# A change to a kernel

A Trainium2 kernel in raw Bass. Each change is traced through the code before it is run; then its result is given, and at the end why.

## The inputs

From the reference program:

~~~python
D_MODEL = 1024
BATCH = 1
SEQ = 256
DEPTH = 2
N_META = 16
BLOCK = 128
MLA_HEADS = 4
Q_LORA = 256
KV_LORA = 256
QK_NOPE = 128
QK_ROPE = 64
QK_HEAD = QK_NOPE + QK_ROPE
V_HEAD = 128
MLA_WIDTH = MLA_HEADS * V_HEAD
RET_HEADS = 4
RET_HEAD = 128
RET_WIDTH = RET_HEADS * RET_HEAD
MIX_WIDTH = MLA_WIDTH + RET_WIDTH
IN_SIZES = (Q_LORA, KV_LORA, QK_ROPE, RET_WIDTH, RET_WIDTH, RET_WIDTH, RET_WIDTH)
N_IN = sum(IN_SIZES)
D_FF = -(-(8 * D_MODEL) // (3 * 256)) * 256
ROPE_BASE = 10000.0
EPS = 1e-6
NEG_INF = -1e30
GRID_W = 64
CTX_LEN = 256
N_MIXERS = 3
N_POOL_LAYERS = len(range(0, DEPTH, N_MIXERS))
N_DIFF_LAYERS = len(range(1, DEPTH, N_MIXERS))
N_NAT_LAYERS = len(range(2, DEPTH, N_MIXERS))
D_FF_2 = ((8 * D_MODEL // 3 + 255) // 256) * 256
N_MOD = 9
POOL_WINDOWS = (2, 4, 8, 16)
POOL_GROUPS = len(POOL_WINDOWS)
POOL_GW = D_MODEL // POOL_GROUPS
DIFF_HEADS = 8
DIFF_HD = D_MODEL // DIFF_HEADS // 2
NAT_HEADS = 16
NAT_HD = D_MODEL // NAT_HEADS
def setup_inputs(seed=0):
    out = dict(first_inputs(seed))
    for name, value in second_inputs(seed + 1).items():
        if name != "x":
            out[name + "_2"] = value
    return out
def setup_inputs(seed=0):
    import zlib
    import numpy as np
    out = dict(_drawn_inputs(seed))
    spreads = {}
    factors = {'q_a_norm_g': 4.433,
     'q_norm_g': 4.878,
     'k_norm_g': 4.316,
     'mla_out_norm_g': 3.22,
     'ret_norm_g': 5.916,
     'ret_norm_b': 5.604,
     'ffn_norm_g': 3.307,
     'ada_b_2': 6.915,
     'pool_scale_2': 23.113,
     'diff_lam_2': 6.103,
     'diff_subln_g_2': 200.0,
     'ctx_2': 3.047,
     'norm_g_2': 4.728,
     'ffn_w_in_2': 2.729,
     'ffn_w_out_2': 2.731}
    for name, (base, spread) in spreads.items():
        noise = np.random.default_rng([zlib.crc32(name.encode()), seed]).standard_normal(out[name].shape)
        drawn = base * np.exp(spread * noise) if base else spread * noise
        out[name] = __import__('jax').numpy.asarray(drawn.astype(out[name].dtype))
    for name, factor in factors.items():
        out[name] = (out[name] * factor).astype(out[name].dtype)
    return out
~~~

## The kernel

This version passes the check below. Parts that the changes do not touch are left out, as marked.

~~~python
from contextlib import ExitStack
import numpy as np
import concourse.bass as bass
from concourse import mybir
F32 = mybir.dt.float32
F32R = mybir.dt.float32r
ALU = mybir.AluOpType
ACT = mybir.ActivationFunctionType
AX = mybir.AxisListType
P = 128
D = 1024
KT = D // P
DEPTH = 2
N_META, SEQ, CTX = 16, 256, 256
T1 = N_META + SEQ
T2 = SEQ + CTX
TALL = N_META + T2
HEADS = 4
LORA_T = 2
ROPE = 64
QK_HEAD = 192
FF_T = 22
FF_A, FF_B = 12, 10
N_MOD = 9
MOD_T = N_MOD * KT
DHEADS = 8
# ... lines 27 to 37 left out
S_LAT, S_RQ, S_RK, S_RV, S_MIX, S_OUT, S_FFN1 = 0, 2, 4, 6, 8, 14, 18
MIX_TILES = (16, 16, 12, 8, 8, 8)
# ... lines 40 to 46 left out
S_QKV = S_F4 + FFN_SLOTS
S_WO = S_QKV + 12
# ... lines 49 to 55 stand in the diff
C_BAND = C_DEC + HEADS * T1
C_EPS = C_BAND + 8 * BAND
NC_ = C_EPS + 2
M_NORM, M_LAT, M_Q, M_K, M_RET, M_MLA, NCOL = 0, 16, 22, 34, 46, 58, 70
def constant_tables():
    t = np.zeros((P, NC_), np.float32)
    t[:, C_ID:C_ID + P] = np.eye(P)
# ... lines 63 to 85 stand in the diff
    n = np.arange(SEQ)
    axis = np.where((i % DHD < DHD // 2)[:, None], (n // GRID_W)[None, :], (n % GRID_W)[None, :])
    rope(C_CD, C_SD, axis, DHD // 2, i % 16)
    for h in range(HEADS):
        g = np.log(1.0 - 2.0 ** (-5.0 - h))
        diff = np.arange(T1)[None, :] - i[:, None]
# ... lines 92 to 102 left out
def build(nc, dram, out):
    ctx = ExitStack()
    with ctx:
        def sb(name, shape, dt=F32, where=ctx, align=32):
            return where.enter_context(nc.sbuf_tensor(name, shape, dt, align_bytes=align))
        def sem(name):
            return ctx.enter_context(nc.semaphore(name))
# ... lines 110 to 116 left out
        sqb = sb("sqb", [P, 4, T2])
        tn = sb("tn", [P, 2, T2])
# ... lines 119 to 123 left out
        tab = sb("tab", [P, NC_])
# ... lines 125 to 140 left out
        with ExitStack() as mix1:
            lat = sb("lat", [P, 4, T1], F32, mix1)
            zq = sb("zq", [P, HEADS, T1], F32, mix1)
            zk = sb("zk", [P, HEADS, T1], F32, mix1)
            zv = sb("zv", [P, HEADS, T1], F32, mix1)
            sgz = sb("sgz", [P, HEADS, T1], F32, mix1)
            kpe = sb("kpe", [P, T1], F32, mix1)
            krp = sb("krp", [P, HEADS, T1], F32, mix1)
            qf = sb("qf", [P, 6, T1], F32, mix1)
# ... lines 150 to 152 left out
            ret_p = sb("ret_p", [P, 2, RET_COLS], F32, mix1)
            ksq = sb("ksq", [P, 4, T1], F32, mix1)
# ... lines 155 to 161 stand in the diff
                ret_flat[:, 0:HEADS * 144].rearrange("p (h n) -> p h n", n=144), zk]
        ksq_flat, zv_flat, sqb_flat = (x[:, :, :].rearrange("p a n -> p (a n)") for x in (ksq, zv, sqb))
        turned = [[sqb_flat[:, 1024:1088]], [sqb_flat[:, 0:512], sqb_flat[:, 512:1024]],
                  [ksq_flat[:, 0:512], zv_flat[:, 0:512], zv_flat[:, 512:1024]]]
        mo = [qf[:, :, :].rearrange("p a n -> p (a n)")[:, 512 * q:512 * (q + 1)] for q in range(3)]
# ... lines 167 to 169 left out
        with ExitStack() as mix3:
            dq = sb("dq", [P, DHEADS, SEQ], F32, mix3)
            dk = sb("dk", [P, DHEADS, T2], F32, mix3)
            dvn = sb("dvn", [P, 4, D], F32, mix3)
            dp = sb("dp", [P, 2, 2, T2], F32, mix3)
            dat = sb("dat", [P, 2, 4, P], F32, mix3)
            dy = sb("dy", [P, T2], F32, mix3)
            dsm = sb("dsm", [P, 6, 32], F32, mix3)
# ... lines 178 to 184 stand in the diff
        mbt = ctx.enter_context(nc.psum_tensor("mbt", [P, 4, 512], F32))
        mb = [mbt[:, i, :] for i in range(4)]
        tab_in, vec_in, tok_in = sem("tab_in"), sem("vec_in"), [sem("tok_in0"), sem("tok_in1")]
        raw_in = [sem("raw_in0"), sem("raw_in1")]
        hi_ready, lo_ready, slot_done, evac_done = sem("hi_ready"), sem("lo_ready"), sem("slot_done"), sem("evac_done")
# ... lines 190 to 207 left out
        qk_sq, q_col, k_col, q_mean, k_mean, q_rcol, k_rcol, k_row, qr_gain = (sem(n) for n in (
            "qk_sq", "q_col", "k_col", "q_mean", "k_mean", "q_rcol", "k_rcol", "k_row", "qr_gain"))
# ... lines 210 to 213 left out
            "mla_s", "mla_ss", "mla_mean", "mla_rcol", "mla_f", "mla_y", "scale_ready"))
# ... lines 215 to 221 stand in the diff
        std_ready, ret_v = sem("std_ready"), sem("ret_v")
# ... lines 223 to 240 left out
        def col(t, c):
            return t[:, c:c + 1]
        def done_at(s):
            return s + 3
# ... lines 245 to 275 left out
        def ada_phases():
            r, turns = {}, [0, 0]
            for f, (it, per) in ADA.items():
                for ph, ((n, final), p) in enumerate(zip(per, PAIRS)):
                    r[f, ph] = (it, n, final, tuple(turns))
                    for count, times in ((n, p - 1), (final, 1)):
                        it += count * times
                        for t in range(count):
                            turns[t % 2] += times
            assert it == DEPTH * MOD_T
            return r
# ... lines 287 to 294 stand in the diff
        MO = [mb[2], mb[0], mb[3]]
# ... lines 296 to 311 left out
        def wait_evac(e, L, i):
            if i in LAST_TILE:
                e.wait_ge(evac_done, done_at(slot_base(L) + LAST_TILE[i]))
            else:
# ... lines 316 to 327 stand in the diff
        M_O = 16
        def k_slot(p):
            return S_QKV + 4 + 2 * p
        def v_slot(p):
# ... lines 332 to 339 stand in the diff
            return S_QKV + 5 + u // 2
        block = ctx.enter_context(nc.Block())
        @block.sync
        def _(sp):
            for k in range(0, KT, KT // 2):
                sp.dma_start(R[:, k:k + KT // 2, 0:T1], dram["tok"][:, k:k + KT // 2, :]).then_inc(tok_in[k // 4], 16)
            sp.dma_start(vec1[:, :], dram["vec1"]).then_inc(vec_in, 16)
            sp.dma_start(tab[:, 0:C_CM], dram["tab"][:, 0:C_CM]).then_inc(tab_in, 16)
            def load(p, b, src, tiles):
                sp.wait_ge(lo_ready, free_at(2 * p + b))
                sp.dma_start(raw[b][:, 0:tiles, :], src).then_inc(raw_in[b], 16)
# ... lines 351 to 355 left out
            def ffn(p0, f):
                half = [FF_A // 2, KT // 2, FF_B // 2, KT // 2]
# ... lines 358 to 364 left out
            for L in range(DEPTH):
                pl = L * (L1_SLOTS // 2)
                for b in range(2):
                    load(pl, b, dram["win"][L, b], SIDE_T)
                if L == 0:
                    sp.dma_start(tab[:, C_CM:NC_], dram["tab"][:, C_CM:NC_]).then_inc(rest_in, 16)
# ... lines 371 to 373 left out
                if L == 0:
                    sp.dma_start(cond[:, :, :], dram["cond"]).then_inc(cond_in, 16)
                    sp.dma_start(lamv[:, :, :], dram["lam"]).then_inc(cond_in, 16)
                    sp.dma_start(vec2[:, :], dram["vec2"]).then_inc(cond_in, 16)
                    sp.dma_start(R[:, :, T1:TALL], dram["ctx"]).then_inc(ctx_in, 16)
                load(pl + 4, 0, dram["mixa"][L], MIX_TILES[0])
# ... lines 380 to 387 stand in the diff
                ffn(pl + S_FFN1 // 2, L)
            ffn(S_F2 // 2, 2)
            for b in range(2):
                load(S_POOL // 2, b, dram["pool"][b], KT)
# ... lines 392 to 400 left out
            for k in range(0, KT, 2):
                sp.wait_ge(out_ready, k // 2 + 1)
                sp.dma_start(out[:, k:k + 2, :], R[:, k:k + 2, N_META:T1]).then_inc(out_done, 16)
            sp.wait_ge(out_done, 4 * 16)
        @block.gpsimd
        def _(pool):
            nc.gpsimd.memset(mhalf[:, :], -0.5).then_inc(half_ready, 1)
            pool.wait_ge(half_ready, 1)
            def load_ada(f):
                for ph in range(4):
                    it, n, final, _ = PHASES[f, ph]
                    if n == 4 and (f, ph) == (2, 0):
                        pool.wait_ge(ada_used, it + 2)
                    def pair(i, count):
                        for r in range(count):
                            pool.wait_ge(ada_used, it + i * n + r + (2 if n == 1 else 1))
                            nc.gpsimd.dma_start(ada_w[r % 2][:, :], dram["ada"][it + i * n + r]).then_inc(ada_in[r % 2], 16)
# ... lines 418 to 427 left out
                nc.gpsimd.tensor_tensor(rcol[:, c:c + cols], mcol[:, c:c + cols], mhalf[:, 0:cols], ALU.pow).then_inc(done, 1)
# ... lines 429 to 435 stand in the diff
                nc.gpsimd.tensor_tensor(ra[:, k % 2, :], tile, tab[:, cc:cc + n], ALU.mult).then_inc(rot_c, 1)
            def context_sum(ks):
                pool.wait_ge(ctx_in, 16)
                sq = tn[:, :, T2 - P:T2]
                for k in ks:
# ... lines 441 to 449 left out
                    nc.gpsimd.tensor_tensor(total, total, sq, ALU.add).then_inc(cs_sum, 1)
            for L in range(DEPTH):
                base = L * L1_SLOTS
# ... lines 453 to 457 left out
                for k in range(8):
                    s = (S_RQ if k < 4 else S_RK) + (k % 4) // 2
                    rope(L * ROPES1, k, rope1(k), T1, rot_a, lambda e, s=s: e.wait_ge(evac_done, done_at(base + s)))
                rope(L * ROPES1, 8, rope1(8), T1, rot_a, lambda e: e.wait_ge(kpe_ready, L + 1))
                for k in (9, 10):
                    rope(L * ROPES1, k, rope1(k), T1, rot_a, lambda e, k=k: e.wait_ge(qr_gain, L * 2 + k - 8))
# ... lines 464 to 493 left out
            def d_rotations(ks):
                for k in ks:
                    rope(DEPTH * ROPES1, k, rope2(k), SEQ, drot_a, lambda e, k=k: e.wait_ge(evac_done, done_at(rope2_slot(k))))
# ... lines 497 to 508 left out
        def _(pe):
# ... lines 510 to 584 left out
            def gemm_part(b, hi, lo, c, ks, ready, r0, done=False):
                a = slice(c * SEQ, (c + 1) * SEQ)
                for k in ks:
                    pe.wait_ge(ready, r0 + k + 1)
# ... lines 589 to 623 left out
            def gemm_first(p, b, kt, mt, hi, lo, n, ready, r0, order=None, part=(True, True)):
# ... lines 625 to 628 left out
                for i, k in enumerate(order):
                    first, final = part[0] and i == 0, part[1] and i == len(order) - 1
                    pe.wait_ge(ready, r0 + i + 1)
# ... lines 632 to 639 left out
            def gemm(p, b, kt, mt, hi, lo, n, ready=None, r0=0, early=None, thin=None, between=None):
                s = 2 * p + b
                if ready is not None:
                    pe.wait_ge(ready, r0 + kt - 2)
# ... lines 644 to 648 left out
                for m in range(mt):
# ... lines 650 to 654 left out
                    for k in range(kt):
                        if ready is not None and m == 0 and k >= kt - 2:
                            pe.wait_ge(ready, r0 + k + 1)
# ... lines 658 to 668 left out
            def ffn(p0, f, xi, n, after, before=None):
                hi, lo = xn(0, n)
                mh, ml = mid(n)
                for half, (up, cnt) in enumerate(((FF_A // 2, FF_A), (FF_B // 2, FF_B))):
# ... lines 673 to 697 left out
                    with pe.Fori(0, KT // 2 - halved) as i:
                        for b in range(2):
                            gemm(p0 + i, b, cnt, 1, mh, ml, n, mid_ready, f * FF_T + (0 if half == 0 else FF_A))
                    p0 = p0 + KT // 2
                    if halved:
                        for b in range(2):
# ... lines 704 to 715 stand in the diff
                norm(2 * L)
# ... lines 717 to 725 stand in the diff
                            o, z = VT[j][0:tn_, h * P:(h + 1) * P], zv[:, h, t0:t0 + tn_]
                            if r:
                                last = nc.tensor.transpose(o, z, ident)
                            else:
                                last = mm(o, z, tab[:, C_CENTRE:C_CENTRE + P], start=True, stop=True)
                        last.then_inc(vt_ready, 1)
                def tile_gemm(i, j0, kt, hi, lo, ks=None, thin=None):
                    ks = ks or range(kt)
                    s = slot_base(L) + (sum(i > t for t in LAST_TILE))
                    if ks[0] == 0:
                        pe.wait_ge(lo_ready, done_at(s))
                        if i < 2:
                            pe.wait_ge(evac_done, done_at(base + S_RV))
# ... lines 739 to 763 left out
                pe.wait_ge(evac_done, done_at(base + 1))
                gemm(pl + 1, 1, KT, 2, hi, lo, T1, thin=lat_thin)
# ... lines 766 to 774 stand in the diff
                    for m in range(2):
                        tile_gemm(T_KV + 2 * h + m, j0 + m * LORA_T, LORA_T, lambda k: cn_hi[:, LORA_T + k, :],
                                  lambda k: cn_lo[:, LORA_T + k, :])
                def r_scores(h):
                    pe.wait_ge(rope_done, L * ROPES1 + 4 + h + 1)
# ... lines 780 to 787 left out
                def r_pv(h):
# ... lines 789 to 791 left out
                    else:
                        pe.wait_ge(evac_done, done_at(base + S_RV + 1))
# ... lines 794 to 814 left out
                def r_thin(k):
                    for i in range(2 * k - 4, 2 * k - 2) if k >= 2 else ():
                        t0 = TT1[i // HEADS][0]
                        last = mm(RO[0][:, i:i + 1], sqb[:, i % HEADS, t0:t0 + P], ones[:, 0:1], start=True, stop=True)
                        if i == 11:
                            last.then_inc(ret_col, 1)
# ... lines 821 to 834 stand in the diff
                pe.wait_ge(lat_ready, L * 4 + 4)
                kv_gemm(0, 4)
                r_pv(0)
                kv_gemm(1, 8)
# ... lines 839 to 850 stand in the diff
                pe.wait_ge(qk_sq, L * 19 + 19)
# ... lines 852 to 902 left out
                pe.wait_ge(rope_done, L * ROPES1 + 11)
# ... lines 904 to 1044 left out
            ffn(S_F3 // 2, 3, 6, T2, 6, 7)
            ffn(S_F4 // 2, 4, 7, T2, 7, 8)
            hq, lq = xn(0, SEQ)
# ... lines 1048 to 1063 stand in the diff
                    o = gp[0][m][:, 0:T2]
                    j = m * KT + k
# ... lines 1066 to 1085 left out
            def wo_part(j, ms):
                s = S_WO + j
                if ms[0] == 0:
                    pe.wait_ge(lo_ready, done_at(s))
# ... lines 1090 to 1096 stand in the diff
                    if j == 3 and m == 7:
# ... lines 1098 to 1112 left out
            def d_scores(u):
                h, q = DUNITS[u]
                pe.wait_ge(rope_done, r0 + DHEADS + h + 1)
# ... lines 1116 to 1143 left out
                    last = nc.tensor.transpose(mb[2][:, i * P:(i + 1) * P], dy[:, i * P:(i + 1) * P], ident)
                last.then_inc(o_turn, 1)
# ... lines 1146 to 1156 stand in the diff
            v_part(0, 3)
            for u in range(UNITS):
# ... lines 1159 to 1162 left out
                if p < 4:
                    if i < 2:
# ... lines 1165 to 1172 stand in the diff
                if u >= 4 and i == 0:
                    o_turned(u // 4 - 1)
# ... lines 1175 to 1189 left out
        def _(act):
# ... lines 1191 to 1195 left out
            def square(ni, m, s, side):
# ... lines 1197 to 1200 left out
                A(sqb[:, side, 0:n], R[:, m, c0:c0 + n], ACT.Square).then_inc(sq_ready, 1)
            def norm1(ni):
                n = NORMS[ni][1]
                for k in range(KT):
                    act.wait_ge(t_ready, tiled(ni) + k + 1)
                    A(xn_hi[:, k, 0:n], tn[:, k % 2, 0:n], ACT.Copy).then_inc(xh_ready, 1)
            def square_x(ni, m):
                act.wait_ge(res_x, 2 * ended(ni) + m - (KT - 2) + 1)
                act.wait_ge(sq_used, summed(ni) + m + 1)
                A(sqb[:, m % 2, 0:SEQ], R[:, m, N_META:T1], ACT.Square).then_inc(xq_ready, 1)
            def square_ctx(ni, m, s):
                act.wait_ge(evac_done, done_at(s))
                act.wait_ge(sq_used, summed(ni) + m + 1)
                A(sqb[:, m % 2, SEQ:T2], R[:, m, T1:TALL], ACT.Square).then_inc(sq_ready, 1)
# ... lines 1215 to 1236 left out
            def out_slots(s0, ni, tiles, halves=False):
# ... lines 1238 to 1241 left out
                for g in range(4):
# ... lines 1243 to 1247 left out
                    if g == 3:
                        act.wait_ge(slot_done, done_at(s0 + 3))
                        late_high(4)
                        late_high(5)
                    act.wait_ge(evac_done, done_at(s0 + g))
# ... lines 1253 to 1259 left out
            def ffn(p0, n, nxt, ni, late=None):
                for half, (up, cnt) in enumerate(((FF_A // 2, FF_A), (FF_B // 2, FF_B))):
                    j0 = (late or 0) * FF_T + (0 if half == 0 else FF_A)
                    def silu(p, j, b):
                        if late is None:
                            act.wait_ge(slot_done, done_at(2 * p + b))
                            A(sg[:, b, 0:n], gp[b][0][:, 0:n], ACT.Silu).then_inc(sg_ready, 1)
# ... lines 1267 to 1315 left out
                    for b in range(2):
# ... lines 1317 to 1320 left out
                        if half == 1 and b == 0:
                            square(ni, KT - 2, 2 * p0 - 2, b)
            def layer1(L):
                base = L * L1_SLOTS
                pl = L * (L1_SLOTS // 2)
                def nxt(s):
# ... lines 1327 to 1332 stand in the diff
                    ops = [(d, gp[b][m][:, 0:T1], func) for m, d in enumerate(dst)]
                    if square is not None:
                        ops += [(d, gp[b][m][:, 0:T1], ACT.Square) for m, d in enumerate(square)]
# ... lines 1336 to 1350 left out
                def ret_out(h):
                    act.wait_ge(rpv_done, L * HEADS + h + 1)
                    A(zq[:, h, :], RO[h % 2][:, 0:T1], ACT.Copy).then_inc(ro_ready, 1)
                def ret_square(h):
                    act.wait_ge(k_col, L + 1)
                    act.wait_ge(ro_ready, L * HEADS + h + 1)
                    A(sqb[:, h, 0:T1], zq[:, h, :], ACT.Square).then_inc(osq_ready, 1)
                norm1(2 * L)
                for j in range(2):
                    copies(S_LAT + j, [lat[:, 2 * j, :], lat[:, 2 * j + 1, :]], square=[qsq[:, 2 * j, :], qsq[:, 2 * j + 1, :]])
# ... lines 1361 to 1366 stand in the diff
                            A(cn_hi[:, i, :], lat[:, i, :], ACT.Copy).then_inc(lat_h, 1)
                tile(T_KPE, kpe[:, :])
                v_evac(0)
                for m in range(4):
                    tile(T_Q + m, qf[:, m, :])
# ... lines 1372 to 1421 left out
                for h in range(HEADS):
                    act.wait_ge(y_f, L * HEADS + h + 1)
                    A(xn_hi[:, HEADS + h, 0:T1], zq[:, h, :], ACT.Copy).then_inc(y_h, 1)
# ... lines 1425 to 1466 left out
            def pool_squares(c, ks):
                for k in ks:
# ... lines 1469 to 1477 left out
                    A(sqb[:, k % 4, 0:SEQ], r, ACT.Square).then_inc(pool_sq, 1)
# ... lines 1479 to 1519 left out
            def q_evac(s):
                b = s % 2
                act.wait_ge(slot_done, done_at(S_QKV + s))
# ... lines 1523 to 1528 stand in the diff
                    last = A(dk[:, 2 * p + m, :], gp[0][m][:, :], ACT.Copy)
# ... lines 1530 to 1549 left out
            def o_square(g):
# ... lines 1551 to 1553 left out
                A(sqb[:, 0, :], mb[3][:, :], ACT.Square).then_inc(o_sq, 1)
            def o_high(g):
                act.wait_ge(o_turn, g + 1)
                for i in range(2):
                    A(oh[:, 2 * g + i, :], mb[2][:, i * SEQ:(i + 1) * SEQ], ACT.Identity, scale=subg[:, 0:1]).then_inc(o_hi, 1)
# ... lines 1559 to 1567 stand in the diff
            split(v_slot(1) // 2, 1, SIDE_T)
            for u in range(UNITS):
                fresh = u % 2 == 0 and 2 <= u <= 14
                s = step_slot(u)
# ... lines 1572 to 1577 stand in the diff
                if u < UNITS - 1:
                    d_exp(u + 1)
# ... lines 1580 to 1587 left out
            def wo_square(m):
# ... lines 1589 to 1593 left out
                A(sqb[:, m % 2, 0:SEQ], R[:, m, N_META:T1], ACT.Square).then_inc(sq_ready, 1)
# ... lines 1595 to 1605 left out
        def _(dve):
# ... lines 1607 to 1618 left out
            def add_square(ni, m, side):
# ... lines 1620 to 1623 left out
                V.tensor_tensor(ssum[:, 0:n], ssum[:, 0:n], sqb[:, side, 0:n], ALU.add).then_inc(sq_used, 1)
            def norm_columns(ni):
                cols = len(token_tiles(NORMS[ni][1]))
                dve.wait_ge(col_done, 2 * whole(ni) + 1)
                V.tensor_scalar(mpart[:, 0:cols], mb[0][:, 0:cols], 1.0 / D, EPS, ALU.mult, ALU.add).then_inc(part_ready, 1)
# ... lines 1629 to 1633 left out
            def half_columns(ni, c):
# ... lines 1635 to 1637 left out
                V.tensor_scalar(mpart[:, 0:2], mb[0][:, 0:2], 1.0 / D, EPS, ALU.mult, ALU.add).then_inc(hpart_ready, 1)
# ... lines 1639 to 1644 left out
            def halved_end(p0, ni, gate, tiles):
# ... lines 1646 to 1654 left out
                V.tensor_tensor(ssum[:, 0:SEQ], ssum[:, 0:SEQ], sqb[:, 0, 0:SEQ], ALU.add).then_inc(xs_used, 1)
# ... lines 1656 to 1671 left out
                V.tensor_tensor(ssum[:, SEQ:T2], ssum[:, SEQ:T2], sqb[:, 0, SEQ:T2], ALU.add).then_inc(sq_used, 1)
# ... lines 1673 to 1676 left out
            def scaled_half(ni, c, k):
                l, which = HALF_MOD[ni]
                t_sem, _, done, x0 = half_of(ni, c)
# ... lines 1680 to 1685 left out
            def lo_half(ni, c, k):
                l, which = HALF_MOD[ni]
                _, h_sem, done, x0 = half_of(ni, c)
                a = slice(c * SEQ, (c + 1) * SEQ)
                dve.wait_ge(h_sem, x0 + k + 1)
                V.scalar_tensor_tensor(xn_lo[:, k, a], tn[:, k % 2, a], mods[:, l * MOD_T + 3 * which * KT + k, c:c + 1],
                                       xn_hi[:, k, a].bitcast(F32), ALU.add, ALU.subtract).then_inc(done, 1)
# ... lines 1693 to 1739 left out
            def ada(it, b, turn):
# ... lines 1741 to 1744 left out
                V.tensor_tensor_reduce(ada_w[b][:, :], ada_w[b][:, :], cond[:, 1, :], 1.0, 0.0,
                                       ALU.mult, ALU.add, macc[:, b, 1:2]).then_inc(ada_sum, 1)
                dve.wait_ge(ada_sum, it + 1)
                V.tensor_tensor(mods[:, bass.ds(it, 1), :], macc[:, b:b + 1, :],
                                vec2[:, bass.ds(W_ADAB + it, 1)].unsqueeze(2).to_broadcast([P, 1, 2]), ALU.add).then_inc(ada_used, 1)
            def ffn(p0, f, n, residual, nxt, ni, gate=None, late=(), scaled_by=None):
                def modulation(ph, i, b, ends=None):
                    it, n, final, turns = PHASES.get((f, ph), (0, 0, 0, None))
                    ends = isinstance(i, int) if ends is None else ends
                    count = final if ends else n
# ... lines 1755 to 1761 left out
                for half, (up, cnt) in enumerate(((FF_A // 2, FF_A), (FF_B // 2, FF_B))):
                    j0 = f * FF_T + (0 if half == 0 else FF_A)
                    def hidden_scaled(p, j, b):
                        dve.wait_ge(slot_done, done_at(2 * p + b))
                        V.tensor_tensor(sg[:, b, 0:n], gp[b][0][:, 0:n], ssum[:, 0:n], ALU.mult).then_inc(gate_scaled, 1)
                        if not isinstance(j, int) or j0 + j >= 2:
                            dve.wait_ge(mid_ready, j0 + j - 1)
                        V.tensor_tensor(midf[:, b, 0:n], gp[b][1][:, 0:n], ssum[:, 0:n], ALU.mult).then_inc(evac_done, 1)
# ... lines 1770 to 1773 left out
                    def hidden(p, j, b):
                        dve.wait_ge(sg_ready, j0 + j + 1)
                        V.tensor_tensor(midf[:, b, 0:n], sg[:, b, 0:n], gp[b][1][:, 0:n], ALU.mult).then_inc(evac_done, 1)
# ... lines 1777 to 1899 left out
            def gated_residual(l, which, n):
                def go(s, m, b, bank=0, last=True):
                    if bank == 0:
                        dve.wait_ge(slot_done, done_at(s))
                    for c in range(n // SEQ):
                        r = R[:, m, N_META + c * SEQ:N_META + (c + 1) * SEQ]
                        x = V.scalar_tensor_tensor(r, gp[b][bank][:, c * SEQ:(c + 1) * SEQ],
                                                   gcol[:, (l * 3 + which) * KT + m, c:c + 1], r, ALU.mult, ALU.add)
# ... lines 1908 to 1920 stand in the diff
                def nxt(s):
                    split(pl + (s + 2) // 2, s % 2, SIDE_T)
                def mix_split(i):
                    split((slot_base(L) + i) // 2, i % 2, MIX_TILES[i])
                def mean(c, rows_, bank, b0, cols, width, done=None):
# ... lines 1926 to 1950 left out
                for s in range(4, 8):
# ... lines 1952 to 1958 stand in the diff
                        cn_low(2 * s - 12)
                        cn_low(2 * s - 11)
                def q_squares(n):
                    for m in (2 * n, 2 * n + 1):
                        wait_evac(dve, L, T_Q + m)
                        V.tensor_tensor(qsq[:, m, :], qf[:, m, :], qf[:, m, :], ALU.mult).then_inc(qk_sq, 1)
# ... lines 1965 to 1973 left out
                def k_squares(h):
                    if h == 2:
                        dve.wait_ge(rope_done, L * ROPES1 + 11)
                    wait_evac(dve, L, T_KV + 2 * h)
                    V.tensor_tensor(ksq[:, h, :], kf[:, h, :], kf[:, h, :], ALU.mult).then_inc(qk_sq, 1)
                    dve.wait_ge(qk_sq, L * 19 + 12 + 2 * h)
                    V.tensor_tensor(ksq[0:64, h, :], ksq[0:64, h, :], qsq[0:64, 6, :], ALU.add).then_inc(qk_sq, 1)
                wait_evac(dve, L, T_KPE)
                V.tensor_tensor(qsq[:, 6, :], kpe[:, :], kpe[:, :], ALU.mult).then_inc(qk_sq, 1)
                V.tensor_scalar(kpe[:, :], kpe[:, :], col(lv, V_KR), None, ALU.mult).then_inc(kpe_ready, 1)
                q_squares(0)
# ... lines 1985 to 1991 stand in the diff
                    a = slice(64 * (h % 2), 64 * (h % 2) + 64)
                    V.tensor_tensor(qsq[a, h, :], qsq[a, h, :], qsq[a, 4 + h // 2, :], ALU.add).then_inc(qk_sq, 1)
                for k in (4, 5):
                    V.tensor_scalar(qf[:, k, :], qf[:, k, :], col(lv, V_QR), None, ALU.mult).then_inc(qr_gain, 1)
                decay(1)
                k_squares(0)
# ... lines 1998 to 2004 stand in the diff
                k_squares(3)
# ... lines 2006 to 2088 left out
                dve.wait_ge(evac_done, done_at(base + S_MIX + 5))
# ... lines 2090 to 2118 left out
                if L == DEPTH - 1:
                    dve.wait_ge(cs_col, 1)
                    V.tensor_scalar(mcol[:, M_CTX:M_CTX + 2], mb[3][:, 0:2], 1.0 / D, EPS, ALU.mult, ALU.add).then_inc(cs_mean, 1)
# ... lines 2122 to 2132 left out
            def lambda_products():
                dve.wait_ge(cond_in, 48)
                for j in range(2):
                    V.tensor_tensor_reduce(sqb[:, 2, j * DHD:(j + 1) * DHD], lamv[:, 2 * j, :], lamv[:, 2 * j + 1, :], 1.0, 0.0,
                                           ALU.mult, ALU.add, lams[:, j:j + 1]).then_inc(lam_dve, 1)
                V.tensor_scalar(subg[:, :], vec2[:, W_SUB:W_SUB + 1], 1.0 - LAM_INIT, None, ALU.mult).then_inc(lam_ready, 1)
            def lambda_sum():
# ... lines 2140 to 2142 left out
                V.tensor_scalar(lams[:, 5:6], lams[:, 4:5], -LAM_INIT, None, ALU.add).then_inc(lam_ready, 1)
# ... lines 2144 to 2230 left out
            r0 = DEPTH * ROPES1
# ... lines 2232 to 2237 left out
            def d_mix(u):
# ... lines 2239 to 2245 left out
                V.scalar_tensor_tensor(dp[:, u % 2, 0, :], dp[:, u % 2, 1, :], dsm[:, 4, u:u + 1], dp[:, u % 2, 0, :],
                                       ALU.mult, ALU.add).then_inc(pn_ready, 1)
            def o_stats(g):
# ... lines 2249 to 2252 left out
                V.tensor_reduce(dsm[:, 5, a], sqb[:, 0, :].rearrange("p (u n) -> p u n", n=P), AX.X, ALU.add).then_inc(o_ss, 1)
# ... lines 2254 to 2257 left out
                V.tensor_scalar(mcol[:, M_O + 4 * g:M_O + 4 * g + 4], dsm[:, 5, a], EPS, None, ALU.add).then_inc(o_mean, 1)
# ... lines 2259 to 2268 left out
            def o_low(g):
                dve.wait_ge(o_hi, 2 * g + 2)
                for i in range(2):
                    V.scalar_tensor_tensor(ol[:, 2 * g + i, :], mb[2][:, i * SEQ:(i + 1) * SEQ], subg[:, 0:1],
# ... lines 2273 to 2279 stand in the diff
            d_rotations(range(4, DHEADS))
            split(k_slot(1) // 2, 0, SIDE_T)
            d_rotations((DHEADS, DHEADS + 1))
# ... lines 2283 to 2336 left out
def lay_out(a):
# ... lines 2338 to 2341 left out
    win, mixa, mixb, mixc, rg, wout = [], [], [], [], [], []
    for l in range(DEPTH):
# ... lines 2344 to 2346 left out
        kpe = slots(tiles_of(np.concatenate([w[:, 512:576]] * 2, axis=1)), 1)[0]
# ... lines 2348 to 2351 left out
        mixa.append(np.concatenate([kpe, q[0], q[1]], axis=1))
        mixb.append(np.concatenate([q[2], kv[0], kv[1], kv[2]], axis=1))
        mixc.append(np.concatenate([kv[3], gate[0]], axis=1))
# ... lines 2355 to 2402 left out
def kernel(**inputs):
# ... lines 2404 to 2407 left out
    dram = {k[3:]: nc.dram_tensor(k, v.shape, F32, kind="ExternalInput").ap() for k, v in arrays.items()}
# ... lines 2409 to 2412 left out
~~~

## The check

Each version is built for the chip and then run in the instruction-level simulator with its race detector on. The run must end, and the outputs must be finite and agree with the reference within bounds. A version can fail by a data race, a semaphore race, a deadlock, NaN or inf, wrong values, a read of memory that it has not written, or a refusal by the build. The simulator fills memory that was never written with NaN and refuses most reads of bytes that still belong to an earlier tile.

## Change 1, to the kernel above

~~~diff
--- before.py
+++ after.py
@@ -49,7 +49,7 @@
 S_F5 = S_WO + 4
 V_ATTN, V_QA, V_KVA, V_QN, V_QR, V_KN, V_KR, V_MO, V_RGN, V_RB, V_FFN, NV1 = 0, 8, 10, 12, 13, 14, 15, 16, 20, 24, 28, 36
 W_NORM, W_PS, W_SUB, W_FIN, W_ADAB, NV2 = 0, 48, 56, 57, 65, 209
-C_ID, C_ONES, C_SEL0, C_SEL1, C_PM, C_PR, C_PD, C_MASK, C_CENTRE, C_CM = 0, 128, 896, 897, 256, 384, 512, 640, 768, 898
+C_ID, C_ONES, C_MASK, C_CENTRE, C_SEL0, C_SEL1, C_CM = 0, 128, 256, 384, 512, 513, 514
 C_SM, C_CR, C_SR, C_CD, C_SD = C_CM + T1, C_CM + 2 * T1, C_CM + 3 * T1, C_CM + 4 * T1, C_CM + 4 * T1 + SEQ
 C_DEC = C_SD + SEQ
 BAND = 136
@@ -63,23 +63,15 @@
     t[:, C_ONES:C_ONES + P] = 1.0
     t[:64, C_SEL0] = 1.0
     t[64:, C_SEL1] = 1.0
-    def swap(col, half):
-        for i in range(P):
-            if i % (2 * half) < half:
-                t[i + half, col + i] = -1.0
-            else:
-                t[i - half, col + i] = 1.0
-    swap(C_PM, ROPE // 2)
-    swap(C_PR, P // 2)
-    swap(C_PD, 16)
     i = np.arange(P)
     t[:, C_MASK:C_MASK + P] = np.where(i[None, :] > i[:, None], np.float32(NEG), 0.0)
     t[:, C_CENTRE:C_CENTRE + P] = np.eye(P) - 1.0 / P
     def rope(cc, cs, pos, dim, part):
+        half = dim // 2
         inv = (np.float32(10000.0) ** (-np.arange(0, dim, 2, dtype=np.float32) / np.float32(dim))).astype(np.float32)
         ang = (pos.astype(np.float32) * inv[part][:, None]).astype(np.float32)
         t[:, cc:cc + pos.shape[-1]] = np.cos(ang)
-        t[:, cs:cs + pos.shape[-1]] = np.sin(ang)
+        t[:, cs:cs + pos.shape[-1]] = np.where((i % dim < half)[:, None], -np.sin(ang), np.sin(ang))
     tok = np.arange(T1)[None, :]
     rope(C_CM, C_SM, tok, ROPE, i % (ROPE // 2))
     rope(C_CR, C_SR, tok, P, i % (P // 2))
@@ -155,7 +147,7 @@
             sm = sb("sm", [P, 8, 12], F32, mix1)
             gqk = sb("gqk", [P, 1], F32, mix1)
         kf = lat
-        rot_a, rot_b = tn[:, :, 0:T1], ksq[:, 2:4, :]
+        rot_a = tn[:, :, 0:T1]
         qsq = sqb[:, :, :].rearrange("p a n -> p (a n)")[:, 0:7 * T1].rearrange("p (a n) -> p a n", n=T1)
         ret_flat = ret_p[:, :, :].rearrange("p a n -> p (a n)")
         prob = [ret_flat[:, 640:704].rearrange("p (h n) -> p h n", n=16),
@@ -178,7 +170,7 @@
         with ExitStack() as mix4:
             oh = sb("oh", [P, DHEADS, SEQ], F32R, mix4)
             ol = sb("ol", [P, DHEADS, SEQ], F32R, mix4)
-        drot_a, drot_b = tn[:, :, 0:SEQ], tn[:, :, SEQ:T2]
+        drot_a = tn[:, :, 0:SEQ]
         gpt = ctx.enter_context(nc.psum_tensor("gpt", [P, 4, 512], F32))
         gflat = [gpt[:, i, :] for i in range(4)]
         gp = [gflat[0:2], gflat[2:4]]
@@ -215,7 +207,7 @@
         mla_ot, mo_hi, mo_lo = sem("mla_ot"), sem("mo_hi"), sem("mo_lo")
         tile_done, tile_evac = sem("tile_done"), sem("tile_evac")
         kpe_ready = sem("kpe_ready")
-        perm_ready, rot_c, rot_s, rope_done = sem("perm_ready"), sem("rot_c"), sem("rot_s"), sem("rope_done")
+        swap_in, swap2_in, rot_c, rot_s, rope_done = sem("swap_in"), sem("swap2_in"), sem("rot_c"), sem("rot_s"), sem("rope_done")
         vt_ready, v_ready = sem("vt_ready"), sem("v_ready")
         rs_ready, rp_ready, rpv_done, ro_ready = sem("rs_ready"), sem("rp_ready"), sem("rpv_done"), sem("ro_ready")
         osq_ready = sem("osq_ready")
@@ -287,8 +279,6 @@
         PHASES = ada_phases()
         ROPES1 = 11
         TT1 = token_tiles(T1)
-        ROT = [mb[0], mb[3]]
-        ROT2 = [mb[0], mb[1]]
         RS = [mb[2], mb[3]]
         RO = [gflat[2], gflat[3]]
         VT = [mb[1], mb[2], mb[3]]
@@ -316,12 +306,12 @@
                 e.wait_ge(tile_evac, ordinary(L, i))
         def rope1(k):
             if k < 8:
-                return (zq if k < 4 else zk)[:, k % 4, :], C_PR, C_CR, C_SR
+                return (zq if k < 4 else zk)[:, k % 4, :], C_CR, C_SR
             if k == 8:
-                return kpe[:, :], C_PM, C_CM, C_SM
-            return qf[:, 4 + k - 9, :], C_PM, C_CM, C_SM
+                return kpe[:, :], C_CM, C_SM
+            return qf[:, 4 + k - 9, :], C_CM, C_SM
         def rope2(k):
-            return (dq if k < DHEADS else dk)[:, k % DHEADS, 0:SEQ], C_PD, C_CD, C_SD
+            return (dq if k < DHEADS else dk)[:, k % DHEADS, 0:SEQ], C_CD, C_SD
         DUNITS = [(h, q) for h in range(DHEADS) for q in range(2)]
         UNITS = len(DUNITS)
         GROUPS = UNITS // 4
@@ -332,8 +322,20 @@
             return S_QKV + 5 + 2 * p
         def rope2_slot(k):
             return S_QKV + k // 2 if k < DHEADS else k_slot((k - DHEADS) // 2)
-        def rope2_bank(k):
-            return mb[1 + k % 2] if k < DHEADS + 2 else gp[0][k % 2]
+        def swapped1(k):
+            return ksq[:, k % 4 if k < 8 else 3 if k == 10 else 2, :]
+        def swapped2(k):
+            i = k // 2
+            side = sqb[:, i % 4 if i < 4 else 1 + (i - 4) % 3, :]
+            return side[:, (k % 2) * SEQ:(k % 2 + 1) * SEQ]
+        def swap_parts(half):
+            return [(a, a ^ half) for a in range(0, P, half)]
+        SWAPS1 = [2] * 4 + [4, 4]
+        def swaps_done(L, k):
+            n = k // 2 if k < 8 else 4 if k == 8 else 5
+            return 16 * (L * sum(SWAPS1) + sum(SWAPS1[:n + 1]))
+        def swaps2_done(k):
+            return 16 * 8 * (k // 2 + 1)
         def wo_bank(m):
             return gflat[m % 4][:, (m // 4) * SEQ:(m // 4 + 1) * SEQ]
         def step_slot(u):
@@ -380,8 +382,16 @@
                 load(pl + 4, 1, dram["mixb"][L], MIX_TILES[1])
                 load(pl + 5, 0, dram["mixc"][L], MIX_TILES[2])
                 load(pl + 5, 1, dram["rg"][L, 0], MIX_TILES[3])
-                for b in range(2):
-                    load(pl + 6, b, dram["rg"][L, 1 + b], MIX_TILES[4 + b])
+                sp.wait_ge(kpe_ready, L + 1)
+                sp.wait_ge(rope_done, L * ROPES1 + 8)
+                for a, c in swap_parts(ROPE // 2):
+                    sp.dma_start(swapped1(8)[a:a + ROPE // 2, :], kpe[c:c + ROPE // 2, :]).then_inc(swap_in, 16)
+                load(pl + 6, 0, dram["rg"][L, 1], MIX_TILES[4])
+                sp.wait_ge(qr_gain, L * 2 + 2)
+                sp.wait_ge(rope_done, L * ROPES1 + 9)
+                for a, c in swap_parts(ROPE // 2):
+                    sp.dma_start(ksq[a:a + ROPE // 2, 2:4, :], qf[c:c + ROPE // 2, 4:6, :]).then_inc(swap_in, 16)
+                load(pl + 6, 1, dram["rg"][L, 2], MIX_TILES[5])
                 with sp.Fori(0, 2) as i:
                     for b in range(2):
                         load(pl + S_OUT // 2 + i, b, dram["wout"][L, i * 2 + b], SIDE_T)
@@ -429,7 +439,7 @@
             def norm(ni):
                 inverse_rms(chain(ni), len(token_tiles(NORMS[ni][1])))
             def rope(r0, k, item, n, ra, ready):
-                tile, _, cc, _ = item
+                tile, cc, _ = item
                 ready(pool)
                 if k >= 2:
                     pool.wait_ge(rope_done, r0 + k - 1)
@@ -704,12 +714,6 @@
                             gemm_half(p0 - 1, b, cnt, 0, mh, ml, 0, half_done)
                         gemm_half(p0 - 1, 0, cnt, 1, mh, ml, 1, slot_done, 5, lambda: half_columns(before, 0))
                         gemm_half(p0 - 1, 1, cnt, 1, mh, ml, 1, slot_done, 3, lambda: half_rows(before, 0))
-            def perm(r0, k, item, n, ready, bank):
-                tile, cp, _, _ = item
-                ready(pe)
-                if k >= 2:
-                    pe.wait_ge(rot_s, r0 + k - 1)
-                mm(bank[:, 0:n], tab[:, cp:cp + P], tile, start=True, stop=True).then_inc(perm_ready, 1)
             def layer1(L):
                 base = L * L1_SLOTS
                 pl = L * (L1_SLOTS // 2)
@@ -717,9 +721,6 @@
                 hi, lo = xn(0, T1)
                 gemm_first(pl, 0, KT, 2, hi, lo, T1, xn_ready, 2 * L * KT)
                 gemm(pl, 1, KT, 2, hi, lo, T1)
-                def rotations(ks, s):
-                    for k in ks:
-                        perm(L * ROPES1, k, rope1(k), T1, lambda e: e.wait_ge(evac_done, done_at(base + s)), ROT[k % 2])
                 def v_turn(r):
                     for j, (t0, tn_) in enumerate(MTOK if r else TOK):
                         for h in range(HEADS):
@@ -766,9 +767,8 @@
                 pe.wait_ge(lat_rcol, L + 1)
                 for j in range(2):
                     rows(mb[1 + j], M_LAT + 3 * j, TT1, 1).then_inc(lat_row, 1)
-                for s, ks in ((S_RK, (0, 1)), (S_RK + 1, (2, 3)), (S_RV, (4, 5)), (S_RV + 1, (6, 7))):
+                for s in (S_RK, S_RK + 1, S_RV, S_RV + 1):
                     gemm(pl + s // 2, s % 2, KT, 2, hi, lo, T1)
-                    rotations(ks, s - 2)
                 def q_gemm(i, j0):
                     tile_gemm(i, j0, LORA_T, lambda k: cn_hi[:, k, :], lambda k: cn_lo[:, k, :])
                 def kv_gemm(h, j0):
@@ -821,14 +821,12 @@
                 first, second = range(0, KT // 2), range(KT // 2, KT)
                 tile_gemm(T_KPE, 0, KT, hi, lo)
                 pe.wait_ge(lat_t, L * 4 + 4)
-                pe.wait_ge(rot_s, L * ROPES1 + 8)
                 pe.wait_ge(evac_done, done_at(base + S_RV + 1))
                 v_turn(0)
                 pe.wait_ge(lat_ready, L * 4 + LORA_T)
                 for m in range(4):
                     q_gemm(T_Q + m, KT + m * LORA_T)
                 r_scores(0)
-                perm(L * ROPES1, 8, rope1(8), T1, lambda e: e.wait_ge(kpe_ready, L + 1), ROT2[0])
                 for m in range(2):
                     q_gemm(T_Q + 4 + m, m * LORA_T)
                 r_scores(1)
@@ -839,12 +837,9 @@
                 r_scores(2)
                 r_pv(1)
                 kv_gemm(2, 12)
-                for k in (9, 10):
-                    perm(L * ROPES1, k, rope1(k), T1, lambda e, k=k: e.wait_ge(qr_gain, L * 2 + k - 8), ROT2[k % 2])
                 r_scores(3)
                 kv_gemm(3, 0)
                 r_pv(2)
-                pe.wait_ge(rot_s, L * ROPES1 + 11)
                 pe.wait_ge(qk_sq, L * 19 + 11)
                 gate(0, first, q_thin)
                 r_pv(3)
@@ -1048,16 +1043,11 @@
             ha, la = xn(0, T2)
             gemm_pair_x(S_QKV // 2, 8, hq, lq, 8 * KT, True)
             r0 = DEPTH * ROPES1
-            def d_rotations(ks):
-                for k in ks:
-                    perm(r0, k, rope2(k), SEQ, lambda e, k=k: e.wait_ge(evac_done, done_at(rope2_slot(k))), rope2_bank(k))
             def k_part(p, m, ks):
                 s = k_slot(p)
                 if m == 0 and ks[0] == 0:
                     pe.wait_ge(lo_ready, done_at(s))
                     pe.wait_ge(evac_done, free_at(s))
-                    if p >= 2:
-                        pe.wait_ge(rot_s, r0 + DHEADS + 2 * p)
                 for k in ks:
                     if p == 0 and m == 0:
                         pe.wait_ge(xc_ready, ctx_tiles(8) + k + 1)
@@ -1090,7 +1080,6 @@
                     pe.wait_ge(o_lo, 2 * j + 2)
                     if j == 0:
                         pe.wait_ge(evac_done, done_at(k_slot(3)))
-                        pe.wait_ge(rot_s, r0 + 2 * DHEADS)
                 for m in ms:
                     if j == 0 and m == 2:
                         pe.wait_ge(evac_done, done_at(v_slot(3)))
@@ -1146,11 +1135,8 @@
             for b in range(2):
                 gemm(S_QKV // 2 + 1, b, KT, 2, hq, lq, SEQ)
             k_part(0, 0, range(KT))
-            d_rotations(range(4))
             k_part(0, 1, range(KT))
-            d_rotations(range(4, DHEADS))
             v_part(0, 0)
-            d_rotations((DHEADS, DHEADS + 1))
             v_part(0, 1)
             d_scores(0)
             v_part(0, 2)
@@ -1165,8 +1151,6 @@
                         k_part(p, i, range(0, 3))
                     else:
                         v_part(p, 2 * i - 4)
-                        if i == 2:
-                            d_rotations((DHEADS + 2 * p, DHEADS + 2 * p + 1))
                 else:
                     wo_part(i // 2, (4 * (i % 2), 4 * (i % 2) + 1))
                 d_pv(u)
@@ -1327,6 +1311,13 @@
                     split(pl + (s + 2) // 2, s % 2, SIDE_T)
                 def mix_split(i):
                     split((slot_base(L) + i) // 2, i % 2, MIX_TILES[i])
+                def swap(s):
+                    z, m = zq if s < S_RK else zk, 2 * (s % 2)
+                    act.wait_ge(evac_done, done_at(base + s))
+                    if s >= S_RK:
+                        act.wait_ge(rope_done, L * ROPES1 + 2 * (s - S_RK) + 2)
+                    for a, c in swap_parts(P // 2):
+                        nc.scalar.dma_start(ksq[a:a + P // 2, m:m + 2, :], z[c:c + P // 2, m:m + 2, :]).then_inc(swap_in, 16)
                 def copies(s, dst, func=ACT.Copy, square=None, then_split=True):
                     act.wait_ge(slot_done, done_at(base + s))
                     b = s % 2
@@ -1361,6 +1352,8 @@
                 for s0, z in ((S_RQ, zq), (S_RK, zk), (S_RV, zv)):
                     for j in range(2):
                         copies(s0 + j, [z[:, 2 * j, :], z[:, 2 * j + 1, :]])
+                        if z is not zv:
+                            swap(s0 + j)
                     if s0 == S_RK:
                         for i in range(4):
                             act.wait_ge(lat_t, L * 4 + i + 1)
@@ -1523,6 +1516,15 @@
                 for m in range(2):
                     last = A(dq[:, 2 * s + m, :], gp[b][m][:, 0:SEQ], ACT.Copy)
                 last.then_inc(evac_done, 1)
+            def swap2(i):
+                s = rope2_slot(2 * i)
+                z, m = dq if i < 4 else dk, 2 * (i % 4)
+                act.wait_ge(evac_done, done_at(s))
+                if i >= 4:
+                    act.wait_ge(rope_done, DEPTH * ROPES1 + (4 if i == 4 else 6 if i == 5 else 8 if i == 6 else 10))
+                to = sqb[:, i % 4 if i < 4 else 1 + (i - 4) % 3, :].rearrange("p (h n) -> p h n", n=SEQ)
+                for a, c in swap_parts(16):
+                    nc.scalar.dma_start(to[a:a + 16, :, :], z[c:c + 16, m:m + 2, 0:SEQ]).then_inc(swap2_in, 16)
             def k_evac(p):
                 act.wait_ge(slot_done, done_at(k_slot(p)))
                 for m in range(2):
@@ -1559,9 +1561,11 @@
             for s in range(4):
                 q_evac(s)
                 split((S_QKV + s) // 2 + 1, s % 2, SIDE_T)
+                swap2(s)
                 if s in (0, 2):
                     norm2_half(8, 1, 1, 1, range(1, 3) if s == 0 else range(3, KT))
             k_evac(0)
+            swap2(4)
             split(k_slot(1) // 2, 0, SIDE_T)
             d_exp(0)
             v_evac(0)
@@ -1572,6 +1576,7 @@
                 if fresh and u <= 12:
                     if u % 4 == 2:
                         k_evac((u + 2) // 4)
+                        swap2(4 + (u + 2) // 4)
                     else:
                         v_evac(u // 4)
                 d_at(u)
@@ -1908,13 +1913,13 @@
                     if last:
                         x.then_inc(evac_done, 1)
                 return go
-            def rope(r0, k, item, n, ra, rb, bank):
-                tile, _, _, cs = item
-                dve.wait_ge(perm_ready, r0 + k + 1)
-                V.tensor_tensor(rb[:, k % 2, :], bank[:, 0:n], tab[:, cs:cs + n], ALU.mult).then_inc(rot_s, 1)
+            def rope(r0, k, item, n, ra, rb, arrived, count):
+                tile, _, cs = item
+                dve.wait_ge(arrived, count)
+                V.tensor_tensor(rb, rb, tab[:, cs:cs + n], ALU.mult).then_inc(rot_s, 1)
                 dve.wait_ge(rot_s, r0 + k + 1)
                 dve.wait_ge(rot_c, r0 + k + 1)
-                V.tensor_tensor(tile, ra[:, k % 2, :], rb[:, k % 2, :], ALU.add).then_inc(rope_done, 1)
+                V.tensor_tensor(tile, ra[:, k % 2, :], rb, ALU.add).then_inc(rope_done, 1)
             def layer1(L):
                 base = L * L1_SLOTS
                 pl = L * (L1_SLOTS // 2)
@@ -1952,7 +1957,7 @@
                     if s < 7:
                         nxt(s)
                     for k in (2 * s - 8, 2 * s - 7):
-                        rope(L * ROPES1, k, rope1(k), T1, rot_a, rot_b, ROT[k % 2])
+                        rope(L * ROPES1, k, rope1(k), T1, rot_a, swapped1(k), swap_in, swaps_done(L, k))
                     if s == 7:
                         nxt(s)
                     if s >= 6:
@@ -1985,7 +1990,7 @@
                 q_squares(1)
                 decay(0)
                 mix_split(2)
-                rope(L * ROPES1, 8, rope1(8), T1, rot_a, rot_b, ROT2[0])
+                rope(L * ROPES1, 8, rope1(8), T1, rot_a, swapped1(8), swap_in, swaps_done(L, 8))
                 q_squares(2)
                 dve.wait_ge(qk_sq, L * 19 + 7)
                 for h in range(HEADS):
@@ -1998,7 +2003,7 @@
                 decay(2)
                 k_squares(1)
                 for k in (9, 10):
-                    rope(L * ROPES1, k, rope1(k), T1, rot_a, rot_b, ROT2[k % 2])
+                    rope(L * ROPES1, k, rope1(k), T1, rot_a, swapped1(k), swap_in, swaps_done(L, k))
                 k_squares(2)
                 decay(3)
                 mix_split(3)
@@ -2273,7 +2278,7 @@
                                            oh[:, 2 * g + i, :].bitcast(F32), ALU.mult, ALU.subtract).then_inc(o_lo, 1)
             def d_rotations(ks):
                 for k in ks:
-                    rope(r0, k, rope2(k), SEQ, drot_a, drot_b, rope2_bank(k))
+                    rope(r0, k, rope2(k), SEQ, drot_a, swapped2(k), swap2_in, swaps2_done(k))
             dve.wait_ge(xc_ready, ctx_tiles(9))
             d_rotations(range(4))
             split(v_slot(0) // 2, 1, SIDE_T)
~~~

### Trace

1. The diff, in order.
   - Constants: the `C_PM`/`C_PR`/`C_PD` matrices are dropped, columns renumbered, and a sign goes into the sine tables.
   - `rot_b`, `drot_b`: removed; `rot_a`, `drot_a` stay in `tn`.
   - Semaphores: `perm_ready` goes; `swap_in` and `swap2_in` arrive.
   - PSUM names `ROT`, `ROT2` and `rope2_bank` go.
   - `rope1`/`rope2` tuples lose one field. New helpers: `swapped1` (in `ksq`), `swapped2` (in `sqb`), `swap_parts`, `swaps_done`, `swaps2_done`.
   - sync: DMAs of `kpe` and `qf[4:6]` into `ksq`, placed among the loads.
   - gpsimd: tuple unpacking only.
   - PE: `perm` and its calls go, with four `rot_s` waits.
   - ACT: `swap(s)` after the q and k evacuations; `swap2(i)` after `q_evac` and `k_evac`.
   - DVE: `rope` waits for a DMA count and multiplies in place.

2. Is the sign right? The old matrix had `t[i + half, col + i] = -1.0` for `i % (2*half) < half`, so with lhsT.T @ rhs output row i was -x[i+half], and +x[i-half] otherwise. The new row is x[i ^ half] with -sin or +sin in the table. For the axis rope, `dim` is `DHD // 2` = 32, half 16, matching `swap(C_PD, 16)` and `swap_parts(16)`. For `C_CM`, half is 32; for `C_CR`, 64. Values agree.

3. Constants layout: ID 0..127, ONES 128..255, MASK 256..383, CENTRE 384..511, SEL 512 and 513, `C_CM` 514. No overlap; the first load of `tab[:, 0:C_CM]` still covers all of them. Closed.

4. Operands. `swap_parts(64)` gives (0,64),(64,0); part 0 moves `z[64:128, m:m+2, :]` to `ksq[0:64, m:m+2, :]`. Partition stepping is in dim 0 only on both sides, and the dtype is F32 throughout, so HWDGE from ACT or SP suits. `kpe` gives four DMAs of [32, T1]; `qf` four of [32, 2, T1]; `swap2` eight of [16, 2, 256]. Legal.

5. Indices. `swapped1(0..7)` is `ksq[k % 4]`, and `swap(S_RQ)` with m=0 fills sides 0,1, `swap(S_RQ+1)` sides 2,3, `S_RK` 0,1 again. Item 8 uses side 2; items 9,10 use 2,3, matching `qf[4:6]`. `swapped2(0)` is `sqb[:,0,0:256]`, `swapped2(1)` is `sqb[:,0,256:512]`, matching the "(h n)" view. For i=4..7 the sides are 1,2,3,1. Closed.

6. Is a side overwritten while still used? `swap(S_RK)` waits `rope_done` L*11+2, so items 0,1 are finished; `S_RK+1` waits +4, items 2,3. The `kpe` DMA waits +8, the `qf` DMA +9. `swap2(4)` waits 4 (side 1 held items 2,3), `swap2(5)` 6 (items 4,5), `swap2(6)` 8 (items 6,7), `swap2(7)` 10 (side 1, items 8,9). `k_squares(0)` and `(1)` write `ksq` 0 and 1, free since item 5; `k_squares(2)` has `dve.wait_ge(rope_done, L * ROPES1 + 11)`. Reuse is guarded. Earlier uses of `sqb` before `swap2(0)` lie partly in left-out lines and are not decided here.

7. Sources: `swap` waits `evac_done` for its slot, so ACT's own writes have completed before the DMA reads them. `kpe` is awaited by `kpe_ready`, `qf` by `qr_gain` L*2+2. Closed.

8. Deadlock? ACT at `swap(S_RK)` waits for items 0,1. DVE reaches them after `nxt(4)`, whose weights' high parts appear to come from ACT's `copies` (lines left out; `then_split=True`), issued before `swap`. SP stops at `kpe_ready` after having issued mixc and rg 0; DVE's `mix_split(2)` precedes rope 8 and uses mixc, already issued. `load(pl + 6, 0)` refills the buffer freed by `mix_split(2)`. Before `load(pl + 6, 1)`, SP waits `qr_gain`, which depends on nothing later. No cycle in printed lines.

9. PE waits removed: `rot_s` protected banks mb[0], mb[3], mb[1] and gp[0] holding permuted tiles; those tiles no longer exist. `r_scores` still waits `rope_done`. Closed.

10. Does the count on `swap_in` identify which DMAs landed? For L=0, `swaps_done(0, 0)` = 16*2 = 32, for items 0 and 1; items 2,3 wait 64; 4,5 wait 96; 6,7 wait 128; item 8 waits 192; 9,10 wait 256. The totals match `SWAPS1` (16 DMAs, 256 per layer).
    The ACT stream: `swap(S_RQ)` issues A0, A1, each `.then_inc(swap_in, 16)`; next come `copies(S_RQ+1)` and `swap(S_RQ+1)`, whose only wait is `act.wait_ge(evac_done, done_at(base + 3))`; it issues B0, B1 on the same `swap_in`. No line makes B0 wait for A0 or A1 to land: the `rope_done` wait stands only under `if s >= S_RK`.

11. Can DVE's wait for 32 be met by the wrong increments? With A0 landed, A1 partly outstanding and B0's early engine completions filling its count, `swap_in` is 16+16 = 32. `dve.wait_ge(arrived, count)` passes, and `V.tensor_tensor(rb, rb, ...)` reads `ksq[64:128, 0, :]` that A1 has not fully written. Could one ACT queue order A before B? The Trainium skill's DMA page says no: completion is not FIFO per issuing engine, and two DMAs in flight on one semaphore let a threshold pass before the earlier DMA has fully landed; it asks for one semaphore per in-flight slot.
    Does DVE's position help? It may reach this wait late, at s=4, but lateness is not an order: nothing before it printed waits for A1. The suspicion stands.

12. Later trips. `swap(S_RK)` waits item 1 finished but not B; C0, C1 can therefore be in flight with B0, B1, while items 2,3 wait 64: the same fault. The SP DMAs are ordered: `rope_done` +8 implies the ACT group consumed, +9 implies the first SP group consumed, so 192 and 256 are unambiguous given the earlier ones.

13. `swap2_in`: `swap2(0)` through `swap2(3)` issue eight DMAs each with only an `evac_done` wait; item 0 waits 128. Up to 32 DMAs are in flight on one semaphore, so increments of later groups can help meet 128. `swap2(4)` and on wait rope counts two groups back, leaving overlap too.

14. Contrast with the printed existing counters: `cond_in` is awaited only at its full 48, `out_done` at its full 64, `raw_in` is per buffer with a load held by `lo_ready`, `ada_in` is per side. Intermediate thresholds over overlapping DMAs are new here.

15. Weighing. Arithmetic, indexing, reuse and legality close; no deadlock shows. The fault met first is the wait at 32 on `swap_in` in layer 0, which increments of `swap(S_RQ+1)` can help meet in place of those of `swap(S_RQ)`. The unordered read of `ksq` is its consequence, a data race of the same cause, but the ambiguous wait is the root. The forecast is a semaphore race; the remaining doubt is whether the detector credits same-queue DMAs with an order.

Verdict before the run: it fails with a semaphore race (chance of passing: 13 in 100).

### Result

The version failed with a semaphore race.

~~~text
SemaphoreRace: DVE (I-12489) waits for semaphore $191 swap_in >= 32, which can be met by Activation (I-9845) (incremented it to 16), Activation (I-9846) (incremented it to 32) and also by Activation (I-9854) (incremented it to 48), Activation (I-9855) (incremented it to 64): on hardware the wait may pass after either.
~~~

## Trying a fix

Steps 10 and 11 found this fault: in layer 0 the wait at 32 needs I-9845 and I-9846 from `swap(S_RQ)`, while I-9854 and I-9855 from `swap(S_RQ+1)` feed the same `swap_in`. Steps 12 and 13 name the same slip, mended here too.

~~~diff
--- before.py
+++ after.py
@@ -331,10 +331,14 @@
         def swap_parts(half):
             return [(a, a ^ half) for a in range(0, P, half)]
+        SWAP = [swap_in, swap2_in]
         SWAPS1 = [2] * 4 + [4, 4]
         def swaps_done(L, k):
             n = k // 2 if k < 8 else 4 if k == 8 else 5
-            return 16 * (L * sum(SWAPS1) + sum(SWAPS1[:n + 1]))
+            return SWAP[n % 2], 16 * (L * sum(SWAPS1[n % 2::2]) + sum(SWAPS1[n % 2:n + 1:2]))
+        def swap2_side(i):
+            return i // 2 if i < 4 else i % 2
         def swaps2_done(k):
-            return 16 * 8 * (k // 2 + 1)
+            i = k // 2
+            return SWAP[swap2_side(i)], 16 * 8 * (DEPTH + (2 if i < 4 else i // 2 + 1))
         def wo_bank(m):
             return gflat[m % 4][:, (m // 4) * SEQ:(m // 4 + 1) * SEQ]
@@ -391,5 +395,5 @@
                 sp.wait_ge(rope_done, L * ROPES1 + 9)
                 for a, c in swap_parts(ROPE // 2):
-                    sp.dma_start(ksq[a:a + ROPE // 2, 2:4, :], qf[c:c + ROPE // 2, 4:6, :]).then_inc(swap_in, 16)
+                    sp.dma_start(ksq[a:a + ROPE // 2, 2:4, :], qf[c:c + ROPE // 2, 4:6, :]).then_inc(SWAP[1], 16)
                 load(pl + 6, 1, dram["rg"][L, 2], MIX_TILES[5])
                 with sp.Fori(0, 2) as i:
@@ -1318,5 +1322,5 @@
                         act.wait_ge(rope_done, L * ROPES1 + 2 * (s - S_RK) + 2)
                     for a, c in swap_parts(P // 2):
-                        nc.scalar.dma_start(ksq[a:a + P // 2, m:m + 2, :], z[c:c + P // 2, m:m + 2, :]).then_inc(swap_in, 16)
+                        nc.scalar.dma_start(ksq[a:a + P // 2, m:m + 2, :], z[c:c + P // 2, m:m + 2, :]).then_inc(SWAP[s % 2], 16)
                 def copies(s, dst, func=ACT.Copy, square=None, then_split=True):
                     act.wait_ge(slot_done, done_at(base + s))
@@ -1522,8 +1526,8 @@
                 act.wait_ge(evac_done, done_at(s))
                 if i >= 4:
-                    act.wait_ge(rope_done, DEPTH * ROPES1 + (4 if i == 4 else 6 if i == 5 else 8 if i == 6 else 10))
+                    act.wait_ge(rope_done, DEPTH * ROPES1 + (4 if i == 4 else 2 * i - 2))
                 to = sqb[:, i % 4 if i < 4 else 1 + (i - 4) % 3, :].rearrange("p (h n) -> p h n", n=SEQ)
                 for a, c in swap_parts(16):
-                    nc.scalar.dma_start(to[a:a + 16, :, :], z[c:c + 16, m:m + 2, 0:SEQ]).then_inc(swap2_in, 16)
+                    nc.scalar.dma_start(to[a:a + 16, :, :], z[c:c + 16, m:m + 2, 0:SEQ]).then_inc(SWAP[swap2_side(i)], 16)
             def k_evac(p):
                 act.wait_ge(slot_done, done_at(k_slot(p)))
@@ -1958,5 +1962,5 @@
                         nxt(s)
                     for k in (2 * s - 8, 2 * s - 7):
-                        rope(L * ROPES1, k, rope1(k), T1, rot_a, swapped1(k), swap_in, swaps_done(L, k))
+                        rope(L * ROPES1, k, rope1(k), T1, rot_a, swapped1(k), *swaps_done(L, k))
                     if s == 7:
                         nxt(s)
@@ -1991,5 +1995,5 @@
                 decay(0)
                 mix_split(2)
-                rope(L * ROPES1, 8, rope1(8), T1, rot_a, swapped1(8), swap_in, swaps_done(L, 8))
+                rope(L * ROPES1, 8, rope1(8), T1, rot_a, swapped1(8), *swaps_done(L, 8))
                 q_squares(2)
                 dve.wait_ge(qk_sq, L * 19 + 7)
@@ -2004,5 +2008,5 @@
                 k_squares(1)
                 for k in (9, 10):
-                    rope(L * ROPES1, k, rope1(k), T1, rot_a, swapped1(k), swap_in, swaps_done(L, k))
+                    rope(L * ROPES1, k, rope1(k), T1, rot_a, swapped1(k), *swaps_done(L, k))
                 k_squares(2)
                 decay(3)
@@ -2279,5 +2283,5 @@
             def d_rotations(ks):
                 for k in ks:
-                    rope(r0, k, rope2(k), SEQ, drot_a, swapped2(k), swap2_in, swaps2_done(k))
+                    rope(r0, k, rope2(k), SEQ, drot_a, swapped2(k), *swaps2_done(k))
             dve.wait_ge(xc_ready, ctx_tiles(9))
             d_rotations(range(4))
~~~

Two alternating counters carry adjacent groups; each reuse follows `rope_done` for the earlier group. Later, groups 0 and 1 are awaited together, as are 2 and 3. Both counters reach 256 before layer 2 and 768 at the end, with no new semaphore. Longer waits in `swap2` should already be implied by earlier scores. The chief remaining risk is an earlier `sqb` or `ksq` reader that the first fault hid. Chance of passing: 72 in 100.

The patched version passed the check.

The run confirms the two counters together with the lengthened waits in `swap2`; no hunk was tested alone, and the patched version was not run on a chip. The patch cures the fault but gives up an overlap: in the rotations of `rope2`, items 0 and 1 now also await group 1, and items 4 and 5 group 3. "Each reuse follows `rope_done`" is false of `swap2(1)` and `swap2(3)`, which join the counter of the group before them without that wait; the full count covers them. `swap(S_RQ)`, `swap(S_RQ+1)`, `swap2(0)` and `swap2(2)` hold no such wait of their own; where they reuse a counter, their order after the earlier layer rests partly on left-out lines. "Earlier scores" rests partly on left-out lines.

## Why change 1 failed

The Trainium skill's DMA page decides it: completion is not FIFO per issuing engine, and two DMAs in flight on one semaphore let a threshold pass before the earlier has landed. On a chip `V.tensor_tensor(rb, rb, ...)` could then read half-written `ksq`, so a chip could compute wrong values too.

In the original kernel, DVE waited on `perm_ready`, raised by PE matmuls, which complete in program order.

The trace in hindsight. Steps 10 and 11 decided it, and the result settles the doubt left in step 15: for this wait the checker gives the increments of these same-queue DMAs on `swap_in` no order.

Step 13, "rope counts two groups back", is false: `swap2(4)` waits for count 4, whose last group is items 2,3 (group 1), three back; `swap2(5)` to `swap2(7)` are also three back.
Step 9's list "mb[0], mb[3], mb[1] and gp[0]" omits mb[2]: `rope2_bank` used `mb[1 + k % 2]`.

The second fault, on `swap2_in`, was never run by itself. The patched version mends it by awaiting groups 0 and 1 together, and 2 and 3 together, and by holding groups 4 to 7 until the earlier groups on their semaphore were counted. Step 8 leaned on left-out lines inside `copies`.

To carry over. When several DMA groups count on one semaphore, check for each intermediate threshold whether the increments of a later group are ordered after the wait, or after the increments that the wait counts; if after neither, add such an order, give the groups in flight separate semaphores, or await all that share one at their full count.
